# A change to a kernel

A Trainium2 kernel in Tile for eight cores. Each change is traced through the code before it is run; then its result is given, and at the end why.

## The inputs

From the reference program:

~~~python
D_MODEL = 1024
BATCH = 1
SEQ = 256
DEPTH = 2
N_MIXERS = 2
N_RG_LAYERS = (DEPTH + 1) // 2
N_AT_LAYERS = DEPTH // 2
NORM_EPS = 1e-6
LRU_WIDTH = D_MODEL
LRU_N_BLOCKS = 4
LRU_BLOCK_W = LRU_WIDTH // LRU_N_BLOCKS
CONV_WIDTH = 4
LRU_C = 8.0
A_MIN, A_MAX = 0.9, 0.999
ATT_WIDTH = D_MODEL
N_HEADS = 8
HEAD_DIM = ATT_WIDTH // N_HEADS
ROT_DIM = HEAD_DIM // 4
ROPE_THETA = 500000.0
MOBA_BLOCK = 256
MOBA_TOPK = 3
Q_CHUNK = 16
kernel_name = "hybrid_rglru_moba_gated"
_drawn_inputs = setup_float32
def setup_float32(seed: int = 0) -> dict:
    key = jax.random.key(0)
    ks = jax.random.split(key, 20)
    na, nb = N_RG_LAYERS, N_AT_LAYERS
    f32 = jnp.float32
    def nrm(k, shape, fan_in):
        return jax.random.normal(k, shape, f32) * (fan_in ** -0.5)
    a_c = jax.random.uniform(ks[9], (na, LRU_WIDTH), f32, A_MIN, A_MAX)
    a0 = a_c ** (1.0 / LRU_C)
    lam = jnp.log(a0) - jnp.log1p(-a0)
    return {
        "x": jax.random.normal(ks[0], (BATCH, SEQ, D_MODEL), f32),
        "rg_norm": 1.0 + 0.02 * jax.random.normal(ks[1], (na, D_MODEL), f32),
        "rg_w_in": nrm(ks[2], (na, D_MODEL, 2 * LRU_WIDTH), D_MODEL),
        "rg_conv_w": nrm(ks[3], (na, CONV_WIDTH, LRU_WIDTH), CONV_WIDTH),
        "rg_conv_b": 0.01 * jax.random.normal(ks[4], (na, LRU_WIDTH), f32),
        "rg_w_rgate": nrm(ks[5], (na, LRU_N_BLOCKS, LRU_BLOCK_W, LRU_BLOCK_W), LRU_BLOCK_W),
        "rg_b_rgate": 0.01 * jax.random.normal(ks[6], (na, LRU_N_BLOCKS, LRU_BLOCK_W), f32),
        "rg_w_igate": nrm(ks[7], (na, LRU_N_BLOCKS, LRU_BLOCK_W, LRU_BLOCK_W), LRU_BLOCK_W),
        "rg_b_igate": 0.01 * jax.random.normal(ks[8], (na, LRU_N_BLOCKS, LRU_BLOCK_W), f32),
        "rg_lambda": lam,
        "rg_w_out": nrm(ks[10], (na, LRU_WIDTH, D_MODEL), LRU_WIDTH),
        "at_norm": 1.0 + 0.02 * jax.random.normal(ks[11], (nb, D_MODEL), f32),
        "at_w_in": nrm(ks[12], (nb, D_MODEL, 4 * ATT_WIDTH), D_MODEL),
        "at_w_out": nrm(ks[13], (nb, ATT_WIDTH, D_MODEL), ATT_WIDTH),
        "final_norm": 1.0 + 0.02 * jax.random.normal(ks[14], (D_MODEL,), f32),
    }
def setup_float32(seed=0):
    import zlib
    import numpy as np
    out = dict(_drawn_inputs(seed))
    spreads = {}
    factors = {'rg_norm': 6.063,
     'rg_b_rgate': 8.0,
     'rg_b_igate': 8.0,
     'at_norm': 8.0,
     'final_norm': 2.879}
    for name, (base, spread) in spreads.items():
        noise = np.random.default_rng([zlib.crc32(name.encode()), seed]).standard_normal(out[name].shape)
        drawn = base * np.exp(spread * noise) if base else spread * noise
        out[name] = __import__('jax').numpy.asarray(drawn.astype(out[name].dtype))
    for name, factor in factors.items():
        out[name] = (out[name] * factor).astype(out[name].dtype)
    return out
def setup_inputs():
    return {k: jnp.asarray(v).astype(jnp.bfloat16) for k, v in setup_float32(0).items()}
~~~

## The kernel

This version passes the check below.

~~~python
import contextlib
import math
import numpy as np
import concourse.bass as bass
from concourse import mybir
AF = mybir.ActivationFunctionType
OP = mybir.AluOpType
AX = mybir.AxisListType
BF = mybir.dt.bfloat16
F32 = mybir.dt.float32
HF = mybir.dt.float16
ALL8 = ("core_a", "core_b", "hbm")
PAIR = ("core_a", "core_b")
def input_shard_spec():
    return {
        "rg_conv_w": (None, None, PAIR),
        "rg_conv_b": (None, PAIR),
        "rg_w_rgate": (None, PAIR, None, "hbm"),
        "rg_b_rgate": (None, PAIR, "hbm"),
        "rg_w_igate": (None, PAIR, None, "hbm"),
        "rg_b_igate": (None, PAIR, "hbm"),
        "rg_lambda": (None, ALL8),
        "rg_w_out": (None, None, ALL8),
        "at_norm": (None, ALL8),
        "at_w_out": (None, None, ALL8),
        "final_norm": (ALL8,),
    }
def rope_tables():
    pos = np.arange(256, dtype=np.float32)
    inv = np.float32(500000.0) ** (-np.arange(0, 32, 2, dtype=np.float32) / np.float32(32))
    ang = (pos[:, None] * inv[None, :]).astype(np.float32)
    c, s = np.cos(ang).T, np.sin(ang).T
    t = np.zeros((32, 512), np.float16)
    t[0:16, 0:256] = c
    t[16:32, 0:256] = c
    t[0:16, 256:512] = s
    t[16:32, 256:512] = s
    return t
def kernel(tc, ins, outs):
    nc = tc.nc
    out = outs[0]
    x = ins["x"]
    EPS = 1e-6
    ET = mybir.EngineType
    V, S, G, T = nc.vector, nc.scalar, nc.gpsimd, nc.tensor
    rope_d = nc.inline_tensor(rope_tables(), name="rope_tab")
    NLE = "natural_log_exp_and_others"
    EXPS = "exp_and_others"
    with (
        tc.sbuf_pool(name="sb", bufs=1) as sb,
        tc.psum_pool(name="ps", bufs=1) as pp,
        tc.manual_schedule(engines={ET.PE, ET.Activation, ET.DVE, ET.SP, ET.Pool}),
    ):
        def st(shape, dt, name):
            return sb.tile(shape, dt, name=name)
        def pt(shape, dt, name, bank):
            return pp.tile(shape, dt, name=name, tag=f"bank{bank}")
        zw = st([128, 512], BF, "zw")
        V.memset(zw[:], 0.0)
        win = ins["rg_w_in"][0].rearrange("(p k) c -> p k c", k=8)
        wa_src = ins["at_w_in"][0].rearrange("(k p) c -> p k c", p=128)
        xr = [st([128, 1024], BF, f"xr{t}") for t in range(2)]
        nc.sync.dma_start(out=xr[0][:], in_=x[0, 0:128])
        S.dma_start(out=xr[1][:], in_=x[0, 128:256])
        S.preload_act_table_set(NLE)
        lamc, bri, gatc = st([128, 1], BF, "lamc"), st([128, 2], BF, "bri"), st([128, 1], BF, "gatc")
        S.dma_start(out=lamc[:], in_=ins["rg_lambda"][0].unsqueeze(1))
        S.dma_start(out=bri[:, 0:1], in_=ins["rg_b_rgate"][0, 0].unsqueeze(1))
        S.dma_start(out=bri[:, 1:2], in_=ins["rg_b_igate"][0, 0].unsqueeze(1))
        onesb = st([128, 128], BF, "onesb")
        G.memset(onesb[:], 1.0)
        ident = st([128, 128], BF, "ident")
        G.affine_select(ident[:], onesb[:], pattern=[[-1, 128]], compare_op=OP.is_equal, fill=0.0, base=0, channel_multiplier=1)
        prmA = st([5, 256], BF, "prmA")
        gx = st([128, 8], BF, "gx")
        G.dma_start(out=gx[:], in_=ins["rg_norm"][0].rearrange("(p k) -> p k", k=8))
        G.dma_start(out=prmA[0:4, :], in_=ins["rg_conv_w"][0])
        G.dma_start(out=prmA[4:5, :], in_=ins["rg_conv_b"][:, :])
        def pair(shape, dt, name):
            return [st(shape, dt, f"{name}{t}") for t in range(2)]
        y = [st([128, 64], HF, f"y{i}") for i in range(4)]
        ye = pair([128, 8, 128], HF, "ye")
        x1g = [st([128, 64], HF, f"x1g{i}") for i in range(4)]
        x1e = pair([128, 8, 128], HF, "x1e")
        s1, s1e = st([128, 2], F32, "s1"), st([128, 8, 2], F32, "s1e")
        og, oe = pair([128, 128], HF, "og"), pair([128, 8, 128], HF, "oe")
        fin, fine = pair([128, 128], BF, "fin"), pair([128, 8, 128], BF, "fine")
        s3, s3e = pair([128, 1], F32, "s3"), pair([128, 8, 1], F32, "s3e")
        gfin = st([128, 128], BF, "gfin")
        shared = [b[:] for b in (*ye, *x1e, s1e, *oe, *fine, *s3e)]
        coll = contextlib.ExitStack()
        cc = coll.enter_context(tc.collective(replica_groups=[list(range(8))], shared_outs=shared, sems=15))
        onesf = st([128, 128], F32, "onesf")
        G.memset(onesf[:], 1.0)
        identf = st([128, 128], F32, "identf")
        G.affine_select(identf[:], onesf[:], pattern=[[-1, 128]], compare_op=OP.is_equal, fill=0.0, base=0, channel_multiplier=1)
        epst = st([128, 1], F32, "epst")
        G.memset(epst[:], EPS)
        xb = st([128, 2, 259], HF, "xb")
        G.memset(xb[:, :, 0:3], 0.0)
        pid = nc.sync.partition_id()
        wxb = [st([128, 4, 256], BF, f"wxb{h}") for h in range(2)]
        for h in range(2):
            nc.sync.dma_start(out=wxb[h][:], in_=win[:, 4 * h:4 * h + 4, bass.ds((pid // 2) * 256, 256)])
        wri = st([128, 2, 256], BF, "wri")
        nc.sync.dma_start(out=wri[:, :, 0:128], in_=ins["rg_w_rgate"][0, 0].rearrange("(j p) e -> p j e", p=128))
        nc.sync.dma_start(out=wri[:, :, 128:256], in_=ins["rg_w_igate"][0, 0].rearrange("(j p) e -> p j e", p=128))
        wg = st([128, 8, 128], BF, "wg")
        nc.sync.dma_start(out=wg[:], in_=win[:, :, bass.ds(pid * 128 + 1024, 128)])
        wo1 = st([128, 8, 128], BF, "wo1")
        nc.sync.dma_start(out=wo1[:], in_=ins["rg_w_out"][0].rearrange("(k p) d -> p k d", p=128))
        xc = st([128, 2, 128], BF, "xc")
        nc.sync.dma_start(out=xc[:], in_=x[0].rearrange("(t p) d -> p t d", p=128)[:, :, bass.ds(pid * 128, 128)])
        nc.sync.dma_start(out=gatc[:], in_=ins["at_norm"][0].unsqueeze(1))
        wa = [st([128, 8, 128], BF, f"wa{j}") for j in range(4)]
        wo2 = st([128, 8, 128], BF, "wo2")
        for j in (1, 0):
            nc.sync.dma_start(out=wa[j][:], in_=wa_src[:, :, bass.ds(pid * 128 + 1024 * j, 128)])
        ropet = st([32, 512], HF, "rope")
        nc.sync.dma_start(out=ropet[:], in_=rope_d[:, :])
        nc.sync.dma_start(out=wa[3][:], in_=wa_src[:, :, bass.ds(pid * 128 + 1024 * 3, 128)])
        nc.sync.dma_start(out=wa[2][:, 0:4, :], in_=wa_src[:, 0:4, bass.ds(pid * 128 + 1024 * 2, 128)])
        def warm(n, w=None, bank=7):
            dps = pt([128, 512], F32, "warm", bank)
            for _ in range(n):
                T.matmul(dps[:], zw[:, 0:128] if w is None else w, zw[:], start=True, stop=True)
        warm(5)
        xT = st([128, 8, 256], HF, "xT")
        ssq = st([128, 2], F32, "ssq")
        scr = [st([128, 1024], BF, f"scr{t}") for t in range(2)]
        xps = [pt([128, 4, 256], BF, "xTp0", 0), pt([128, 2, 256], BF, "xTp1", 1), pt([128, 2, 256], BF, "xTp2", 7)]
        def xslot(k):
            return xps[max(k // 2 - 1, 0)][:, k % (4 if k < 4 else 2), :]
        for k in range(8):
            T.transpose(xslot(k)[:, 0:128], xr[0][:, k::8], ident[:])
        gxf = st([128, 8], F32, "gxf")
        V.scalar_tensor_tensor(scr[0][:], xr[0][:], 1.0, xr[0][:], OP.mult, OP.mult, accum_out=ssq[:, 0:1])
        V.tensor_copy(gxf[:], gx[:])
        for k in range(8):
            T.transpose(xslot(k)[:, 128:256], xr[1][:, k::8], ident[:])
        S.activation(scr[1][:], xr[1][:], AF.Square, accum_out=ssq[:, 1:2])
        lnms = st([128, 2], F32, "lnms")
        rst1 = st([128, 2], F32, "rst1")
        S.activation(lnms[:], ssq[:], AF.Ln, bias=epst[:], scale=1.0 / 1024)
        S.activation(rst1[:], lnms[:], AF.Exp, scale=-0.5)
        pps = pt([128, 16], BF, "prmp", 6)
        T.transpose(pps[:, 0:5], prmA[:, 0:128], ident[0:5, 0:5])
        T.transpose(pps[:, 6:11], prmA[:, 128:256], ident[0:5, 0:5])
        prm = st([128, 2, 6], F32, "prm")
        for k in range(2):
            V.tensor_scalar(xT[:, k, :], xps[0][:, k, :], gxf[:, k:k + 1], None, OP.mult)
        V.tensor_tensor(xT[:, 2:4, :], xps[0][:, 2:4, :], gxf[:, 2:4].unsqueeze(2).broadcast_to([128, 2, 256]), OP.mult)
        V.tensor_copy(prm[:, 0, 0:5], pps[:, 0:5])
        V.tensor_copy(prm[:, 1, 0:5], pps[:, 6:11])
        V.tensor_tensor(xT[:, 4:6, :], xps[1][:, 0:2, :], gxf[:, 4:6].unsqueeze(2).broadcast_to([128, 2, 256]), OP.mult)
        for k in (6, 7):
            S.activation(xT[:, k, :], xps[2][:, k - 6, :], AF.Copy, scale=gxf[:, k:k + 1])
        lamf, gatf_ = st([128, 1], F32, "lamf"), st([128, 1], F32, "gatf")
        V.tensor_copy(lamf[:], lamc[:])
        lam = lamf[:]
        l4 = st([128, 4], F32, "l4")
        V.tensor_scalar(l4[:, 0:1], lam, -1.0, None, OP.mult)
        V.tensor_tensor(l4[:, 0:1], l4[:, 0:1], lam, OP.min)
        dgc = st([128, 2, 4, 128], HF, "dgc")
        for j in range(2):
            for tap in range(4):
                G.affine_select(dgc[:, j, tap, :], prm[:, j, tap:tap + 1].broadcast_to([128, 128]), pattern=[[-1, 128]], compare_op=OP.is_equal, fill=0.0, base=0, channel_multiplier=1)
        rbp = pt([128, 256], F32, "rB1p", 5)
        rB1 = st([128, 256], F32, "rB1")
        xbp = [pt([128, 256], F32, f"xbp{j}", 2 + j) for j in range(2)]
        for k in range(4):
            for j in range(2):
                T.matmul(xbp[j][:], wxb[0][:, k, j * 128:(j + 1) * 128], xT[:, k, :], start=(k == 0), stop=False)
            if k == 1:
                for t in range(2):
                    T.matmul(rbp[:, t * 128:(t + 1) * 128], rst1[:, t:t + 1].broadcast_to([128, 128]), identf[:], start=True, stop=True)
        S.activation(rB1[:], rbp[:], AF.Copy)
        for j in range(2):
            for n, k in enumerate((6, 7, 4, 5)):
                T.matmul(xbp[j][:], wxb[1][:, k - 4, j * 128:(j + 1) * 128], xT[:, k, :], start=False, stop=(n == 3))
        S.activation(l4[:, 1:2], l4[:, 0:1], AF.Exp)
        S.activation(l4[:, 2:3], l4[:, 1:2], AF.Ln, bias=1.0)
        S.preload_act_table_set(EXPS)
        for j in range(2):
            V.tensor_tensor(xb[:, j, 3:259], xbp[j][:], rB1[:], OP.mult)
        cl = st([128, 2], F32, "cl")
        V.scalar_tensor_tensor(l4[:, 3:4], lam, 0.0, l4[:, 2:3], OP.min, OP.subtract)
        V.tensor_scalar(cl[:, 0:1], l4[:, 3:4], 4.0, None, OP.mult)
        cvp = [pt([128, 256], F32, f"cvp{j}", j) for j in range(2)]
        xcv = st([128, 2, 256], HF, "xcv")
        for j in range(2):
            for tap in range(4):
                T.matmul(cvp[j][:], dgc[:, j, tap, :], xb[:, j, tap:tap + 256], start=(tap == 0), stop=(tap == 3))
        V.tensor_scalar(xcv[:, 0, :], cvp[0][:], prm[:, 0, 4:5], None, OP.add)
        V.tensor_scalar(xcv[:, 1, :], cvp[1][:], prm[:, 1, 4:5], None, OP.add)
        hb = st([128, 2], F32, "hb")
        V.tensor_scalar(hb[:], bri[:], 0.5, None, OP.mult)
        hv = V.partition_id() % 2
        gps = pt([128, 256], F32, "gps", 5)
        for k in range(4):
            T.matmul(gps[:], wg[:, k, :], xT[:, k, :], start=(k == 0), stop=False)
        gp = [pt([128, 256], F32, f"gate{gi}", 2 + gi) for gi in range(2)]
        for gi in range(2):
            for j in range(2):
                T.matmul(gp[gi][:], wri[:, j, gi * 128:(gi + 1) * 128], xcv[:, j, :], start=(j == 0), stop=(j == 1))
        for k in range(4, 8):
            T.matmul(gps[:], wg[:, k, :], xT[:, k, :], start=False, stop=(k == 7))
        tr = st([128, 256], F32, "tr")
        S.activation(tr[:], gp[0][:], AF.Tanh, bias=hb[:, 0:1], scale=0.5)
        ti = st([128, 256], F32, "ti")
        S.activation(ti[:], gp[1][:], AF.Tanh, bias=hb[:, 1:2], scale=0.5)
        a = st([128, 256], F32, "a")
        S.activation(a[:], tr[:], AF.Exp, bias=cl[:, 0:1], scale=cl[:, 0:1])
        gs = st([128, 256], F32, "gs")
        V.scalar_tensor_tensor(gs[:], gps[:], 0.5, rB1[:], OP.mult, OP.mult)
        tg = st([128, 256], F32, "tg")
        S.activation(tg[:], gs[:], AF.Tanh)
        S.preload_act_table_set("sqrt_and_others")
        V.tensor_scalar(a[:], a[:], 1.0, None, OP.min)
        a2 = st([128, 256], F32, "a2")
        V.tensor_tensor(a2[:], a[:], a[:], OP.mult)
        mu = st([128, 256], F32, "mu")
        S.activation(mu[:], a2[:], AF.Sqrt, bias=1.0, scale=-1.0)
        S.preload_act_table_set(NLE)
        xi = st([128, 256], F32, "xi")
        V.scalar_tensor_tensor(xi[:], ti[:], 1.0, xcv[:, bass.ds(hv, 1), :].rearrange("p o s -> p (o s)"), OP.add, OP.mult)
        sg = st([128, 256], F32, "sg")
        V.scalar_tensor_tensor(sg[:], tg[:], 1.0, gs[:], OP.add, OP.mult)
        fB = st([128, 256], F32, "fB")
        V.tensor_scalar(fB[:], rB1[:], 1.0, None, OP.min)
        fr, f2n = st([128, 2], F32, "fr"), st([128, 2], F32, "f2n")
        V.tensor_scalar(fr[:], rst1[:], 1.0, None, OP.min)
        V.scalar_tensor_tensor(f2n[:], fr[:], 1.0 / 1024, fr[:], OP.mult, OP.mult)
        V.tensor_copy(gatf_[:], gatc[:])
        gatf = gatf_[:]
        u = st([128, 256], F32, "u")
        V.scalar_tensor_tensor(u[:], xi[:], 0.5, mu[:], OP.mult, OP.mult)
        mask = st([128, 128], BF, "mask")
        zeros = st([128, 128], F32, "zeros")
        G.memset(zeros[:], 0.0)
        G.affine_select(mask[:], zeros[:], pattern=[[-1, 128]], compare_op=OP.is_ge, fill=-1e30, base=0, channel_multiplier=1)
        mask2 = st([128, 256], BF, "mask2")
        G.memset(mask2[:, 0:128], 0.0)
        G.affine_select(mask2[:, 128:256], zeros[:], pattern=[[1, 128]], compare_op=OP.is_ge, fill=-1e30, base=0, channel_multiplier=-1)
        rotm = st([32, 128], HF, "rotm")
        G.memset(rotm[:, 32:128], 0.0)
        G.memset(zeros[0:32, 0:16], -1.0)
        G.affine_select(rotm[:, 0:16], zeros[0:32, 0:16], pattern=[[-1, 16]], compare_op=OP.is_equal, fill=0.0, base=-16, channel_multiplier=1)
        G.affine_select(rotm[:, 16:32], onesf[0:32, 0:16], pattern=[[-1, 16]], compare_op=OP.is_equal, fill=0.0, base=0, channel_multiplier=1)
        nsem = [0]
        def xchg(dst, src):
            i = nsem[0]
            nsem[0] += 1
            inc = cc.remote_dma_broadcast_einops(dst, src[:], remote_sem=cc.sems[i], repeat="R p f -> S p R f")
            cc.wait_inc(cc.sems[i], inc, acquire=[dst])
        hs = st([128, 256], F32, "hscan")
        def scan(i):
            c = slice(i * 64, (i + 1) * 64)
            V.tensor_tensor_scan(hs[:, c], a[:, c], u[:, c], hs[:, i * 64 - 1:i * 64] if i else 0.0, OP.mult, OP.add)
        def gate_y(i):
            c = slice(i * 64, (i + 1) * 64)
            V.tensor_tensor(y[i][:], hs[:, c], sg[:, c], OP.mult)
            xchg(ye[i // 2][:, :, (i % 2) * 64:(i % 2) * 64 + 64], y[i])
        scan(0)
        gate_y(0)
        scan(1)
        scan(2)
        gate_y(1)
        scan(3)
        gate_y(2)
        gate_y(3)
        x1p = [pt([128, 64], F32, f"x1p{i}", (0, 1, 3, 5)[i]) for i in range(4)]
        for i in range(4):
            T.matmul(x1p[i][:], xc[:, i // 2, :], ident[:, (i % 2) * 64:(i % 2) * 64 + 64], start=True, stop=False)
        warm(14)
        sq = pair([128, 128], BF, "sq")
        sqp = pt([128, 2], F32, "sqp", 6)
        for i in range(4):
            for r in range(8):
                T.matmul(x1p[i][:], wo1[:, r, :], ye[i // 2][:, r, (i % 2) * 64:(i % 2) * 64 + 64], start=False, stop=(r == 7))
            V.scalar_tensor_tensor(x1g[i][:], x1p[i][:], gatf, fB[:, i * 64:i * 64 + 64], OP.mult, OP.mult)
            S.activation(sq[i // 2][:, (i % 2) * 64:(i % 2) * 64 + 64], x1p[i][:], AF.Square)
            xchg(x1e[i // 2][:, :, (i % 2) * 64:(i % 2) * 64 + 64], x1g[i])
        kq0 = pt([128, 2, 128], F32, "kq0", 1)
        k1p, q1p = pt([128, 128], F32, "k1p", 3), pt([128, 128], F32, "q1p", 4)
        def proj(dst, w, i):
            for r in range(8):
                T.matmul(dst, wa[w][:, r, :], x1e[i // 2][:, r, (i % 2) * 64:(i % 2) * 64 + 64], start=(r == 0), stop=(r == 7))
        proj(kq0[:, 1, 0:64], 1, 0)
        proj(kq0[:, 0, 0:64], 0, 0)
        for t in range(2):
            T.matmul(sqp[:, t:t + 1], sq[t][:], onesb[:, 0:1], start=True, stop=True)
        V.scalar_tensor_tensor(s1[:], sqp[:], 128.0 * EPS, f2n[:], OP.add, OP.mult)
        xchg(s1e[:], s1)
        V.memset(wa[2][:, 4, 0:1], 0.0)
        nc.sync.dma_start(out=wa[2][:, 4:8, :], in_=wa_src[:, 4:8, bass.ds(pid * 128 + 1024 * 2, 128)])
        V.memset(wo2[:, 0, 0:1], 0.0)
        nc.sync.dma_start(out=wo2[:], in_=ins["at_w_out"][0].rearrange("(k p) d -> p k d", p=128))
        nc.sync.dma_start(out=gfin[:], in_=ins["final_norm"][:].unsqueeze(0).broadcast_to([128, 128]))
        kqs0 = st([128, 2, 128], HF, "kqs0")
        k1s, q1s = st([128, 128], HF, "k1s"), st([128, 128], HF, "q1s")
        kqn = st([128, 4, 128], HF, "kqn")
        rp0 = pt([128, 2, 128], F32, "rp0", 5)
        rpk1, rpq1 = pt([128, 128], F32, "rpk1", 2), pt([128, 128], F32, "rpq1", 3)
        sA, sk1, sq1 = st([32, 2, 128], HF, "sA"), st([32, 128], HF, "sk1"), st([32, 128], HF, "sq1")
        g2p = pt([128, 256], F32, "g2p", 0)
        rb2p = pt([128, 256], F32, "rB2p", 6)
        ssq2, ln2, rst2f = (st([128, 2], F32, n) for n in ("ssq2", "ln2", "rst2f"))
        rB2 = st([128, 256], F32, "rB2")
        vp = [pt([128, 128], F32, f"vp{t}", (1, 6)[t]) for t in range(2)]
        gs2, gc2, e2, sg2 = (pair([128, 128], F32, n) for n in ("gs2", "gc2", "e2", "sg2"))
        rsi, ou = pair([128, 128], F32, "rsi"), pair([128, 128], F32, "ou")
        vs = st([128, 2, 128], HF, "vs")
        C4 = 128.0 ** -0.25
        def g2_mm(t, r0, r1):
            for r in range(r0, r1):
                T.matmul(g2p[:, t * 128:(t + 1) * 128], wa[3][:, r, :], x1e[t][:, r, :], start=(r == 0), stop=(r == 7))
        def v_mm(t):
            for r in range(8):
                T.matmul(vp[t][:], x1e[t][:, r, :], wa[2][:, r, :], start=(r == 0), stop=(r == 7))
        def v_out(t):
            S.activation(vs[:, t, :], vp[t][:], AF.Copy, scale=rst2f[:, t:t + 1])
        def rope(kq, sn, t, n):
            c, d = slice(t * 128, (t + 1) * 128), slice(256 + t * 128, 256 + (t + 1) * 128)
            cos, sin = ropet[:, c], ropet[:, d]
            if n == 2:
                cos, sin = (a_.unsqueeze(1).broadcast_to([32, 2, 128]) for a_ in (cos, sin))
            V.tensor_tensor(sn[:], kq[0:32], sin, OP.mult)
            V.tensor_tensor(kq[0:32], kq[0:32], cos, OP.mult)
        def rope_mm(dst, kq, sn):
            T.matmul(dst[:], ident[:], kq[:], start=True, stop=False)
            T.matmul(dst[:], rotm[:], sn[:], start=False, stop=True)
        def gate_in(t):
            V.tensor_tensor(gs2[t][:], g2p[:, t * 128:(t + 1) * 128], rB2[:, t * 128:(t + 1) * 128], OP.mult)
            G.tensor_scalar(gc2[t][:], gs2[t][:], -80.0, None, OP.max)
            S.activation(e2[t][:], gc2[t][:], AF.Exp, scale=-1.0)
            S.activation(e2[t][:], e2[t][:], AF.Ln, bias=1.0)
            S.activation(e2[t][:], e2[t][:], AF.Exp, scale=-1.0)
            G.tensor_tensor(sg2[t][:], gs2[t][:], e2[t][:], OP.mult)
        nm = pair([128, 1], HF, "nm")
        scp = [pt([128, 128 * (t + 1)], F32, f"sc{t}", (5, 4)[t]) for t in range(2)]
        stp = [pt([128, t + 1, 128], F32, f"st{t}", (7, 2)[t]) for t in range(2)]
        pT = [st([128, t + 1, 128], HF, f"pT{t}") for t in range(2)]
        rsp, op_ = [None, None], [None, None]
        def score_mm(t):
            n = 128 * (t + 1)
            q = kqn[:, 3 * t, :]
            T.matmul(scp[t][:], q, kqn[:, 1:2 + t, :], start=True, stop=False)
            T.matmul(scp[t][:, n - 128:n], ident[:], mask[:], start=False, stop=True)
            T.matmul(stp[t][:], ident[:], mask2[:, 256 - n:256], start=True, stop=False)
            for b in range(t + 1):
                T.matmul(stp[t][:, b, :], kqn[:, 1 + b, :], q, start=False, stop=False)
        def row_max(t):
            V.tensor_reduce(nm[t][:], scp[t][:], AX.X, OP.max, negate=True)
        def max_mm(t):
            i_ = ident[:].unsqueeze(1).broadcast_to([128, t + 1, 128])
            T.matmul(stp[t][:], nm[t][:].broadcast_to([128, 128]), i_, start=False, stop=True)
        def prob_exp(t):
            S.activation(pT[t][:], stp[t][:], AF.Exp)
        def pv_mm(t):
            rsp[t] = pt([128, 128], F32, f"rsp{t}", (0, 3)[t])
            op_[t] = pt([128, 128], F32, f"op{t}", (5, 4)[t])
            for b in range(t + 1):
                T.matmul(rsp[t][:], onesb[:], pT[t][:, b, :], start=(b == 0), stop=(b == t))
            for b in range(t + 1):
                T.matmul(op_[t][:], vs[:, b, :], pT[t][:, b, :], start=(b == 0), stop=(b == t))
        def o_out(t):
            V.reciprocal(rsi[t][:], rsp[t][:])
            V.tensor_tensor(ou[t][:], op_[t][:], sg2[t][:], OP.mult)
            V.tensor_tensor(og[t][:], ou[t][:], rsi[t][:], OP.mult)
            xchg(oe[t][:], og[t])
        proj(kq0[:, 1, 64:128], 1, 1)
        proj(kq0[:, 0, 64:128], 0, 1)
        S.activation(kqs0[:], kq0[:], AF.Copy)
        for i in (2, 3):
            proj(k1p[:, (i % 2) * 64:(i % 2) * 64 + 64], 1, i)
            proj(q1p[:, (i % 2) * 64:(i % 2) * 64 + 64], 0, i)
        V.tensor_reduce(ssq2[:], s1e[:].rearrange("p r t -> p t r"), AX.X, OP.add)
        S.activation(ln2[:], ssq2[:], AF.Ln)
        S.activation(rst2f[:], ln2[:], AF.Exp, scale=-0.5)
        S.activation(k1s[:], k1p[:], AF.Copy)
        S.activation(q1s[:], q1p[:], AF.Copy)
        rope(kqs0, sA, 0, 2)
        rope(k1s, sk1, 1, 1)
        rope(q1s, sq1, 1, 1)
        g2_mm(0, 0, 4)
        for t in range(2):
            T.matmul(rb2p[:, t * 128:(t + 1) * 128], rst2f[:, t:t + 1].broadcast_to([128, 128]), identf[:], start=True, stop=True)
        S.activation(rB2[:], rb2p[:], AF.Copy)
        rope_mm(rp0, kqs0, sA)
        rope_mm(rpk1, k1s, sk1)
        rope_mm(rpq1, q1s, sq1)
        V.scalar_tensor_tensor(kqn[:, 0:2, :], rp0[:], C4, rB2[:, 0:128].unsqueeze(1).broadcast_to([128, 2, 128]), OP.mult, OP.mult)
        V.scalar_tensor_tensor(kqn[:, 2, :], rpk1[:], C4, rB2[:, 128:256], OP.mult, OP.mult)
        V.scalar_tensor_tensor(kqn[:, 3, :], rpq1[:], C4, rB2[:, 128:256], OP.mult, OP.mult)
        g2_mm(0, 4, 8)
        score_mm(0)
        gate_in(0)
        row_max(0)
        g2_mm(1, 0, 8)
        score_mm(1)
        v_mm(0)
        v_out(0)
        max_mm(0)
        prob_exp(0)
        row_max(1)
        gate_in(1)
        v_mm(1)
        v_out(1)
        max_mm(1)
        pv_mm(0)
        prob_exp(1)
        o_out(0)
        pv_mm(1)
        o_out(1)
        x2p = [pt([128, 128], F32, f"x2p{t}", (1, 7)[t]) for t in range(2)]
        for t in range(2):
            T.matmul(x2p[t][:], ident[:], xc[:, t, :], start=True, stop=False)
            for r in range(8):
                T.matmul(x2p[t][:], ye[t][:, r, :], wo1[:, r, :], start=False, stop=False)
        for t in range(2):
            c = slice(t * 128, (t + 1) * 128)
            for r in range(8):
                T.matmul(x2p[t][:], oe[t][:, r, :], wo2[:, r, :], start=False, stop=(r == 7))
            V.tensor_tensor(fin[t][:], x2p[t][:], gfin[:], OP.mult)
            S.activation(scr[0][:, 0:128], x2p[t][:], AF.Square, accum_out=s3[t][:])
            xchg(fine[t][:], fin[t])
            xchg(s3e[t][:], s3[t])
        coll.close()
        ssq3, l3, r3 = (pair([128, 1], F32, n) for n in ("ssq3", "l3", "r3"))
        o = pair([128, 8, 128], BF, "o")
        def out_part(t, r, n, eng):
            V.tensor_scalar(o[t][:, r:r + n, :], fine[t][:, r:r + n, :], r3[t][:], None, OP.mult)
            eng.dma_start(out=out[0, t * 128:(t + 1) * 128, r * 128:(r + n) * 128], in_=o[t][:, r:r + n, :].rearrange("p r d -> p (r d)"))
        def rstd3(t):
            V.tensor_reduce(ssq3[t][:], s3e[t][:].rearrange("p r o -> p o r"), AX.X, OP.add)
            S.activation(l3[t][:], ssq3[t][:], AF.Ln, bias=epst[:], scale=1.0 / 1024)
            S.activation(r3[t][:], l3[t][:], AF.Exp, scale=-0.5)
        rstd3(0)
        out_part(0, 0, 4, nc.sync)
        rstd3(1)
        out_part(0, 4, 4, nc.sync)
        out_part(1, 0, 4, S)
        out_part(1, 4, 4, nc.sync)
~~~

## The check

Each version is built for the chip and then run in the instruction-level simulator with its race detector on. The run must end, and the outputs must be finite and agree with the reference within bounds. A version can fail by a data race, a semaphore race, a deadlock, NaN or inf, wrong values, a read of memory that it has not written, or a refusal by the build. The simulator fills memory that was never written with NaN and refuses most reads of bytes that still belong to an earlier tile. Tile gives a tile its slot at its first write; tiles of one tag take their slots in the order in which the code first writes them, while other ready work may be reordered; a deadlock over slots is found when the kernel is built.

## Change 1, to the kernel above

~~~diff
--- before.py
+++ after.py
@@ -242,11 +242,14 @@
         mask2 = st([128, 256], BF, "mask2")
         G.memset(mask2[:, 0:128], 0.0)
         G.affine_select(mask2[:, 128:256], zeros[:], pattern=[[1, 128]], compare_op=OP.is_ge, fill=-1e30, base=0, channel_multiplier=-1)
-        rotm = st([32, 128], HF, "rotm")
-        G.memset(rotm[:, 32:128], 0.0)
+        rotm = st([128, 128], HF, "rotm")
+        G.memset(rotm[:], 0.0)
         G.memset(zeros[0:32, 0:16], -1.0)
-        G.affine_select(rotm[:, 0:16], zeros[0:32, 0:16], pattern=[[-1, 16]], compare_op=OP.is_equal, fill=0.0, base=-16, channel_multiplier=1)
-        G.affine_select(rotm[:, 16:32], onesf[0:32, 0:16], pattern=[[-1, 16]], compare_op=OP.is_equal, fill=0.0, base=0, channel_multiplier=1)
+        G.affine_select(rotm[0:32, 0:16], zeros[0:32, 0:16], pattern=[[-1, 16]], compare_op=OP.is_equal, fill=0.0, base=-16, channel_multiplier=1)
+        G.affine_select(rotm[0:32, 16:32], onesf[0:32, 0:16], pattern=[[-1, 16]], compare_op=OP.is_equal, fill=0.0, base=0, channel_multiplier=1)
+        sA, snk1, snq1 = st([128, 2, 128], HF, "sA"), st([128, 128], HF, "snk1"), st([128, 128], HF, "snq1")
+        for b in (sA, snk1, snq1):
+            G.memset(b[:], 0.0)
         nsem = [0]
         def xchg(dst, src):
             i = nsem[0]
@@ -302,19 +305,18 @@
         kqn = st([128, 4, 128], HF, "kqn")
         rp0 = pt([128, 2, 128], F32, "rp0", 5)
         rpk1, rpq1 = pt([128, 128], F32, "rpk1", 2), pt([128, 128], F32, "rpq1", 3)
-        sA, sk1, sq1 = st([32, 2, 128], HF, "sA"), st([32, 128], HF, "sk1"), st([32, 128], HF, "sq1")
-        g2p = pt([128, 256], F32, "g2p", 0)
+        g2p = [pt([128, 128], F32, f"g2p{t}", t) for t in range(2)]
         rb2p = pt([128, 256], F32, "rB2p", 6)
         ssq2, ln2, rst2f = (st([128, 2], F32, n) for n in ("ssq2", "ln2", "rst2f"))
         rB2 = st([128, 256], F32, "rB2")
-        vp = [pt([128, 128], F32, f"vp{t}", (1, 6)[t]) for t in range(2)]
+        vp = [pt([128, 128], F32, f"vp{t}", (6, 3)[t]) for t in range(2)]
         gs2, gc2, e2, sg2 = (pair([128, 128], F32, n) for n in ("gs2", "gc2", "e2", "sg2"))
-        rsi, ou = pair([128, 128], F32, "rsi"), pair([128, 128], F32, "ou")
+        ou = pair([128, 128], F32, "ou")
         vs = st([128, 2, 128], HF, "vs")
         C4 = 128.0 ** -0.25
         def g2_mm(t, r0, r1):
             for r in range(r0, r1):
-                T.matmul(g2p[:, t * 128:(t + 1) * 128], wa[3][:, r, :], x1e[t][:, r, :], start=(r == 0), stop=(r == 7))
+                T.matmul(g2p[t][:], wa[3][:, r, :], x1e[t][:, r, :], start=(r == 0), stop=(r == 7))
         def v_mm(t):
             for r in range(8):
                 T.matmul(vp[t][:], x1e[t][:, r, :], wa[2][:, r, :], start=(r == 0), stop=(r == 7))
@@ -325,18 +327,19 @@
             cos, sin = ropet[:, c], ropet[:, d]
             if n == 2:
                 cos, sin = (a_.unsqueeze(1).broadcast_to([32, 2, 128]) for a_ in (cos, sin))
-            V.tensor_tensor(sn[:], kq[0:32], sin, OP.mult)
+            V.tensor_tensor(sn[0:32], kq[0:32], sin, OP.mult)
             V.tensor_tensor(kq[0:32], kq[0:32], cos, OP.mult)
         def rope_mm(dst, kq, sn):
             T.matmul(dst[:], ident[:], kq[:], start=True, stop=False)
             T.matmul(dst[:], rotm[:], sn[:], start=False, stop=True)
         def gate_in(t):
-            V.tensor_tensor(gs2[t][:], g2p[:, t * 128:(t + 1) * 128], rB2[:, t * 128:(t + 1) * 128], OP.mult)
-            G.tensor_scalar(gc2[t][:], gs2[t][:], -80.0, None, OP.max)
+            V.tensor_tensor(gs2[t][:], g2p[t][:], rB2[:, t * 128:(t + 1) * 128], OP.mult)
+            V.tensor_scalar(gc2[t][:], gs2[t][:], -80.0, None, OP.max)
             S.activation(e2[t][:], gc2[t][:], AF.Exp, scale=-1.0)
             S.activation(e2[t][:], e2[t][:], AF.Ln, bias=1.0)
             S.activation(e2[t][:], e2[t][:], AF.Exp, scale=-1.0)
-            G.tensor_tensor(sg2[t][:], gs2[t][:], e2[t][:], OP.mult)
+        def gate_out(t):
+            V.tensor_tensor(sg2[t][:], gs2[t][:], e2[t][:], OP.mult)
         nm = pair([128, 1], HF, "nm")
         scp = [pt([128, 128 * (t + 1)], F32, f"sc{t}", (5, 4)[t]) for t in range(2)]
         stp = [pt([128, t + 1, 128], F32, f"st{t}", (7, 2)[t]) for t in range(2)]
@@ -357,17 +360,24 @@
             T.matmul(stp[t][:], nm[t][:].broadcast_to([128, 128]), i_, start=False, stop=True)
         def prob_exp(t):
             S.activation(pT[t][:], stp[t][:], AF.Exp)
+        rs_col = [None, None]
+        rsi = pair([128, 1], BF, "rsi")
+        def rs_mm(t):
+            rs_col[t] = pt([128, 1], F32, f"rsc{t}", t)
+            for b in range(t + 1):
+                T.matmul(rs_col[t][:], pT[t][:, b, :], onesb[:, 0:1], start=(b == 0), stop=(b == t))
+            with nc.allow_low_precision(reason="reciprocal rounded once to bf16"):
+                V.reciprocal(rsi[t][:], rs_col[t][:])
+        def rb_mm(t):
+            rsp[t] = pt([128, 128], F32, f"rsp{t}", t)
+            T.matmul(rsp[t][:], rsi[t][:].broadcast_to([128, 128]), ident[:], start=True, stop=True)
         def pv_mm(t):
-            rsp[t] = pt([128, 128], F32, f"rsp{t}", (0, 3)[t])
             op_[t] = pt([128, 128], F32, f"op{t}", (5, 4)[t])
-            for b in range(t + 1):
-                T.matmul(rsp[t][:], onesb[:], pT[t][:, b, :], start=(b == 0), stop=(b == t))
             for b in range(t + 1):
                 T.matmul(op_[t][:], vs[:, b, :], pT[t][:, b, :], start=(b == 0), stop=(b == t))
         def o_out(t):
-            V.reciprocal(rsi[t][:], rsp[t][:])
             V.tensor_tensor(ou[t][:], op_[t][:], sg2[t][:], OP.mult)
-            V.tensor_tensor(og[t][:], ou[t][:], rsi[t][:], OP.mult)
+            V.tensor_tensor(og[t][:], ou[t][:], rsp[t][:], OP.mult)
             xchg(oe[t][:], og[t])
         proj(kq0[:, 1, 64:128], 1, 1)
         proj(kq0[:, 0, 64:128], 0, 1)
@@ -381,39 +391,46 @@
         S.activation(k1s[:], k1p[:], AF.Copy)
         S.activation(q1s[:], q1p[:], AF.Copy)
         rope(kqs0, sA, 0, 2)
-        rope(k1s, sk1, 1, 1)
-        rope(q1s, sq1, 1, 1)
+        rope(k1s, snk1, 1, 1)
+        rope(q1s, snq1, 1, 1)
         g2_mm(0, 0, 4)
         for t in range(2):
             T.matmul(rb2p[:, t * 128:(t + 1) * 128], rst2f[:, t:t + 1].broadcast_to([128, 128]), identf[:], start=True, stop=True)
         S.activation(rB2[:], rb2p[:], AF.Copy)
         rope_mm(rp0, kqs0, sA)
-        rope_mm(rpk1, k1s, sk1)
-        rope_mm(rpq1, q1s, sq1)
+        rope_mm(rpk1, k1s, snk1)
+        rope_mm(rpq1, q1s, snq1)
         V.scalar_tensor_tensor(kqn[:, 0:2, :], rp0[:], C4, rB2[:, 0:128].unsqueeze(1).broadcast_to([128, 2, 128]), OP.mult, OP.mult)
         V.scalar_tensor_tensor(kqn[:, 2, :], rpk1[:], C4, rB2[:, 128:256], OP.mult, OP.mult)
         V.scalar_tensor_tensor(kqn[:, 3, :], rpq1[:], C4, rB2[:, 128:256], OP.mult, OP.mult)
         g2_mm(0, 4, 8)
+        g2_mm(1, 0, 5)
         score_mm(0)
         gate_in(0)
         row_max(0)
-        g2_mm(1, 0, 8)
+        g2_mm(1, 5, 8)
         score_mm(1)
+        row_max(1)
+        gate_in(1)
+        max_mm(0)
+        prob_exp(0)
         v_mm(0)
         v_out(0)
-        max_mm(0)
-        prob_exp(0)
-        row_max(1)
-        gate_in(1)
+        max_mm(1)
         v_mm(1)
+        prob_exp(1)
         v_out(1)
-        max_mm(1)
+        rs_mm(0)
         pv_mm(0)
-        prob_exp(1)
+        rs_mm(1)
+        gate_out(0)
+        rb_mm(0)
         o_out(0)
+        gate_out(1)
+        rb_mm(1)
         pv_mm(1)
         o_out(1)
-        x2p = [pt([128, 128], F32, f"x2p{t}", (1, 7)[t]) for t in range(2)]
+        x2p = [pt([128, 128], F32, f"x2p{t}", (6, 7)[t]) for t in range(2)]
         for t in range(2):
             T.matmul(x2p[t][:], ident[:], xc[:, t, :], start=True, stop=False)
             for r in range(8):
~~~

### Trace

1. Hunks in order.
 - Hunk 1: `rotm` goes from [32,128] to [128,128]; `sA`, `snk1`, `snq1` become [128,...] SBUF tiles, zeroed on Pool.
 - Hunk 2: the 32-partition `sA`, `sk1`, `sq1` go; `g2p` splits into two tiles (banks 0, 1); `vp` moves from banks (1,6) to (6,3); the old fp32 `rsi` goes.
 - Hunk 3: `rope` writes `sn[0:32]`; the gate clamp moves from Pool to VectorE; the gate product becomes `gate_out`.
 - Hunk 4: `rs_mm` and `rb_mm` are new, with `rsc{t}` and `rsp{t}` on bank t and `rsi` now [128,1] bf16; `o_out` multiplies by `rsp`.
 - Hunk 5: renames, a new order of calls, and `x2p0` moves from bank 1 to 6.

2. Rotation matrix. `G.memset(rotm[:], 0.0)` writes all 128 rows, then the two selects overwrite [0:32, 0:16] and [0:32, 16:32]. The patterns, bases and inputs are unchanged. `zeros[0:32,0:16]` is set to -1.0 after `mask` and `mask2` have read `zeros`, as before. Rows 32 to 127 are zero and finite.

3. Are rows 32 to 127 of the sine tiles written before the matmul reads them? `for b in (sA, snk1, snq1): G.memset(b[:], 0.0)` covers every byte, then `rope` writes rows 0:32. In `rope_mm`, K is 128 for both `rotm[:]` and `sn[:]`, and rows 32 to 127 contribute 0 x 0. The shapes are [128,2,128] into `rp0` and [128,128] into `rpk1` and `rpq1`. The memset, the VectorE write and the TensorE read overlap on the same tiles, so Tile tracks the edges. Closed by the full memset.

4. Does an early first write collide with another tile's slot? The earlier `sq1` had the same name as the second tile of `pair([128, 128], BF, "sq")`, which is also `sq1`. A memset placed ahead of that tile's Square would have reversed the slot order. The new names `snk1` and `snq1` match no other SBUF name, and `sA` occurs once. `rsi0` and `rsi1` also occur only once now. Closed by the rename. SBUF growth is a few hundred bytes per partition, so no sum is needed.

5. PSUM slots: each tag has one slot, so each next first write needs the previous tile's readers ahead of it. Listed from the attention part on:
 - bank0: x1p0, g2p0, rsc0, rsp0.
 - bank1: x1p1, kq0, g2p1, rsc1, rsp1.
 - bank2: gate0, rpk1, st1.
 - bank3: x1p2, k1p, rpq1, vp1.
 - bank4: q1p, sc1, op1.
 - bank5: x1p3, rp0, sc0, op0.
 - bank6: sqp, rB2p, vp0, x2p0.
 - bank7: warm, st0, x2p1.

6. Could a writer wait for a reader queued behind it?
 - g2p0 follows the x1p0 readers `x1g[0]` and Square, long past. g2p1, at `g2_mm(1, 0, 5)`, follows the `kqs0` copy of kq0, which is earlier.
 - sc0 follows the first `kqn` product, which reads rp0; st1 follows the `kqn[:, 2]` product, which reads rpk1; sc1 follows the `q1s` copy.
 - vp0 follows the `rB2` copy. vp1 follows the `kqn[:, 3]` product, which reads rpq1.
 - rsc0 follows the `gs2[0]` product; rsc1 follows the `gs2[1]` product in `gate_in(1)`. Both precede `rs_mm(0)`.
 - op0 and op1 follow `row_max(0)` and `row_max(1)`. rsp0 and rsp1 follow the reciprocals.
 - x2p0 follows `v_out(0)`; x2p1 follows `prob_exp(0)`.
 Every old reader precedes its successor's first write in program order.

7. Do the engine queues cross? TensorE runs score 0, g2(1,5..7), score 1, max 0, v 0, max 1, v 1, rs 0, pv 0, rs 1, rb 0, rb 1, pv 1. VectorE runs gs2/gc2 of 0, max 0, max 1, gs2/gc2 of 1, reciprocal 0, reciprocal 1, gate_out 0, o_out 0, gate_out 1, o_out 1. ScalarE runs three gate steps of 0, three of 1, exp 0, v_out 0, exp 1, v_out 1. Max 0 on TensorE needs VectorE's `nm[0]`, which needs only score 0. Exp 1 needs max 1, ahead of it in the trace. Reciprocal 1 needs rs 1, which needs pT1 from exp 1; none of these waits on rb 0 or later. `o_out(1)` comes after `pv_mm(1)`. Every dependency points backward, so there is no cycle.

8. Accumulation groups. Splitting g2(1) at r=5 keeps start at r=0 and stop at r=7. Between the halves TensorE writes banks 5 and 7, not bank 1. The `stp` groups sit in banks 7 and 2 until `max_mm`; the matmuls between go to banks 1, 4, 2 and 6. In particular v_mm(0) in bank 6 lies between max 0 and max 1 and touches neither st bank. The Trainium skill's PSUM page says a first matmul clears the bits of its whole bank and quadrants only; no other open group shares one. Closed by the bank table.

9. Bank collisions: the PSUM page forbids two engines in one bank and quadrant at once. Splitting g2p lets VectorE read bank 0 while TensorE continues in bank 1. Two live tiles never share a bank here, and accesses within one tile are ordered by Tile.

10. New arithmetic. In `rs_mm`, `pT[t][:, b, :]` is [key, query] as the stationary operand and `onesb[:, 0:1]` moves, so `rsc[q] = sum_k pT[k,q]`, with b running 0 for t=0 and 0, 1 for t=1. In `rb_mm`, the stationary value at [k,m] is `rsi[k]` and `ident` moves, so `rsp[m,n] = rsi[n]`: the reciprocal of query n on every row. `op_` is `vs.T @ pT`, that is [dim, query], so the product in `o_out` indexes correctly. `sg2` is also [dim, query], from `wa[3].T @ x1e`.

11. Is the broadcast legal and the precision enough? A [128,1] operand broadcast to [128,128] as the stationary side, with `ident` moving, is 16-bit on both sides. The reciprocal reads one PSUM tensor and writes bf16 in SBUF, under `nc.allow_low_precision`. Rounding once to bf16 costs at most about 2^-8 relative, 0.4%, on the attention output, and the final output is itself bf16. A row sum is at least close to 1 because the row max is subtracted, with only fp16 rounding of `nm`; no zero reciprocal can occur.

12. Engine operands. `V.tensor_scalar(gc2, gs2, -80.0, ...)` is SBUF to SBUF fp32. `gate_out` reads two SBUF tiles both starting at partition 0, so VectorE's quadrant hazard does not arise. Each `o_out` product has one PSUM input: `op_`, then `rsp`. The VectorE page says a read after a write on the same engine needs a semaphore; Tile generates it for gs2 to gc2 and ou to og.

13. Sources before reads. `e2` is complete from ScalarE before `gate_out`, since `gate_in` is called first; `vs[:, 0]` and `vs[:, 1]` are written by `v_out` before `pv_mm`. Exchanges remain 4 + 4 + 1 + 2 + 4 = 15, matching `sems=15`, in the same order.

14. Weighing: no step found a fault. The riskiest new access is the full-height read of `sn[:]` in `rope_mm`, closed by `G.memset(b[:], 0.0)`; next is bank 1's chain kq0, g2p1, rsc1, rsp1, closed by program order. The remaining doubt is the bf16 reciprocal against unseen bounds, and the builder's acceptance of its guard. The forecast is that the version passes.

Verdict before the run: it passes the check (chance of passing: 90 in 100).

### Result

The version passed the check.

## Why change 1 passed

A near version deadlocked:

~~~text
concourse.bass_interp.DeadlockException: Deadlock detected!
Tile sq1_409 (needed by I-444, InstActivation from kernel.py::285) is waiting for a slot of tag 'sq1' (without tag= or offset=, a tile's tag is its name) of pool 'sb' (bufs=1); all of that tag's slots are held by sq1_364.
If the tiles on a line above must be live at the same time, raise bufs= for their tag or give some of them another tag.
Core 0, ins I-456, InstActivation from kernel.py::285 deadlocked waiting for instruction I-444, InstActivation from kernel.py::285 to start in instruction I-456
[cut]
~~~

From that version to this one:

~~~diff
--- before.py
+++ after.py
@@ -248,6 +248,6 @@
         G.affine_select(rotm[0:32, 0:16], zeros[0:32, 0:16], pattern=[[-1, 16]], compare_op=OP.is_equal, fill=0.0, base=-16, channel_multiplier=1)
         G.affine_select(rotm[0:32, 16:32], onesf[0:32, 0:16], pattern=[[-1, 16]], compare_op=OP.is_equal, fill=0.0, base=0, channel_multiplier=1)
-        sA, sk1, sq1 = st([128, 2, 128], HF, "sA"), st([128, 128], HF, "sk1"), st([128, 128], HF, "sq1")
-        for b in (sA, sk1, sq1):
+        sA, snk1, snq1 = st([128, 2, 128], HF, "sA"), st([128, 128], HF, "snk1"), st([128, 128], HF, "snq1")
+        for b in (sA, snk1, snq1):
             G.memset(b[:], 0.0)
         nsem = [0]
@@ -392,6 +392,6 @@
         S.activation(q1s[:], q1p[:], AF.Copy)
         rope(kqs0, sA, 0, 2)
-        rope(k1s, sk1, 1, 1)
-        rope(q1s, sq1, 1, 1)
+        rope(k1s, snk1, 1, 1)
+        rope(q1s, snq1, 1, 1)
         g2_mm(0, 0, 4)
         for t in range(2):
@@ -399,6 +399,6 @@
         S.activation(rB2[:], rb2p[:], AF.Copy)
         rope_mm(rp0, kqs0, sA)
-        rope_mm(rpk1, k1s, sk1)
-        rope_mm(rpq1, q1s, sq1)
+        rope_mm(rpk1, k1s, snk1)
+        rope_mm(rpq1, q1s, snq1)
         V.scalar_tensor_tensor(kqn[:, 0:2, :], rp0[:], C4, rB2[:, 0:128].unsqueeze(1).broadcast_to([128, 2, 128]), OP.mult, OP.mult)
         V.scalar_tensor_tensor(kqn[:, 2, :], rpk1[:], C4, rB2[:, 128:256], OP.mult, OP.mult)
~~~

The place most easily broken is the early first write of the sine tiles. A tile's tag defaults to its name, and pool `sb` has `bufs=1`, so two tiles of one name share one slot. `sq = pair([128, 128], BF, "sq")` makes tiles named `sq0` and `sq1`; the second takes the Square of `x1p[2]` and `x1p[3]` and is read by the `sqp` matmuls.

In the kernel before the change, the sine tile `sq1` was first written in `rope`, after those matmuls, so it took the slot once the Square tile was done. The change moves the first write up to `G.memset(b[:], 0.0)`, ahead of the Square. Under the old name the zeroed sine tile holds slot `sq1` until its last reader, `rope_mm(rpq1, q1s, sq1)`. The Square needs that slot first, yet `rope_mm` lies behind it: the squares lead through `s1`, `s1e` and `rst2f` to the `rb2p` matmuls, queued on TensorE before `rope_mm`.

The message shows this: an `InstActivation` needs `sq1_409` while `sq1_364` holds tag `sq1`. Counted from the hunk's line numbers, line 285 is the `S.activation(sq[i // 2]...` Square, and no other ScalarE instruction writes a tile of that name, so `sq1_409` is the Square tile and `sq1_364` is the sine tile. The line that keeps this version right is `sA, snk1, snq1 = ...`, whose names match no other tile. The near version differs only in those names.

On a chip. No chip run of this version is shown, and a pass in the simulator leaves that open.

The trace in hindsight. The forecast was right, and step 4 decided it: it found that `sq1` is also the second tile of `pair(..., "sq")` and that the memset would come before that tile's Square. The near run confirms this.

Step 4 is false in "SBUF growth is a few hundred bytes per partition". A tile of 32 partitions already reserves its bytes on all 128, so the taller `rotm` and sine tiles cost nothing more. The separate slot for `snq1` adds 256 bytes per partition, while the two fp32 `rsi` tiles that went held 1024, so SBUF use falls.

That slip did not touch the forecast, since less SBUF is needed than before.

The pass settles the bf16 reciprocal's accuracy against the check and the builder's acceptance of `allow_low_precision`. Recounted, 4 + 4 + 1 + 2 + 4 gives 15 exchanges.

To carry over. When a tile's first write is moved earlier, compare its name with every name that helpers such as `pair` generate in a `bufs=1` pool: a shared name is a shared slot, and the new order of first writes can close a cycle.
